# A change to a kernel

A Trainium2 kernel in Tile. Each change is traced through the code before it is run; then its result is given, and at the end why.

## The inputs

From the reference program:

~~~python
D_MODEL = 1024
BATCH = 1
SEQ = 512
DEPTH = 2
GRID_W = 64
CTX_LEN = 256
EPS = 1e-6
ROPE_BASE = 10000.0
ATTN_BLOCK = 128
A_HEADS = 4
A_DK = 128
A_DV = 128
A_WIDTH = A_HEADS * A_DK
HGRN_CHUNK = 16
B_HEADS = 4
B_HALF = 64
B_DV = 2 * B_HALF
B_WIDTH = B_HEADS * B_DV
EVEN_IN = 5 * A_WIDTH + 3 * B_WIDTH
C_HEADS = 16
C_KV_HEADS = 4
C_HEAD_DIM = 64
C_WINDOW = 128
ODD_IN = (C_HEADS + 2 * C_KV_HEADS) * C_HEAD_DIM
N_EXPERTS = 16
N_GROUPS = 4
EXPERTS_PER_GROUP = N_EXPERTS // N_GROUPS
TOP_K = 2
D_EXPERT = 1024
MOE_BLOCK = 128
N_EVEN = (DEPTH + 1) // 2
N_ODD = DEPTH // 2
kernel_name = 'hybrid_hgrn2_diffattn_swa_groupmoe_dit'
F32 = jnp.float32
_drawn_inputs = setup_inputs
def setup_inputs(seed: int = 0) -> dict:
    key = jax.random.key(seed)
    ks = jax.random.split(key, 24)
    d = D_MODEL
    nrm = jax.random.normal
    return {
        'x': nrm(ks[0], (BATCH, SEQ, d), F32),
        'c': nrm(ks[1], (BATCH, d), F32),
        'ctx': nrm(ks[2], (BATCH, CTX_LEN, d), F32),
        'c_ctx': nrm(ks[3], (d,), F32),
        'ada_w': nrm(ks[4], (DEPTH, d, 6 * d), F32) * (0.5 * d ** -0.5),
        'ada_b': nrm(ks[5], (DEPTH, 6 * d), F32) * 0.02,
        'norm_mix_g': 1.0 + 0.02 * nrm(ks[6], (DEPTH, d), F32),
        'norm_ffn_g': 1.0 + 0.02 * nrm(ks[7], (DEPTH, d), F32),
        'even_w_in': nrm(ks[8], (N_EVEN, d, EVEN_IN), F32) * d ** -0.5,
        'even_w_out': nrm(ks[9], (N_EVEN, A_WIDTH + B_WIDTH, d), F32) * (A_WIDTH + B_WIDTH) ** -0.5,
        'hgrn_lb_logits': 0.1 * nrm(ks[10], (DEPTH + 1, 2, A_WIDTH), F32),
        'hgrn_onorm_g': 1.0 + 0.02 * nrm(ks[11], (N_EVEN, A_DV), F32),
        'diff_lambda': 0.1 * nrm(ks[12], (N_EVEN, 4, B_HALF), F32),
        'diff_subln_g': 1.0 + 0.02 * nrm(ks[13], (N_EVEN, B_DV), F32),
        'odd_w_qkv': nrm(ks[14], (N_ODD, d, ODD_IN), F32) * d ** -0.5,
        'odd_w_out': nrm(ks[15], (N_ODD, C_HEADS * C_HEAD_DIM, d), F32) * (C_HEADS * C_HEAD_DIM) ** -0.5,
        'swa_sink': 0.5 * nrm(ks[16], (N_ODD, C_HEADS), F32),
        'router_w': nrm(ks[17], (d, N_EXPERTS), F32) * d ** -0.5,
        'router_b': 0.01 * nrm(ks[18], (N_EXPERTS,), F32),
        'moe_w_gate': nrm(ks[19], (DEPTH, N_EXPERTS, d, D_EXPERT), F32) * d ** -0.5,
        'moe_w_up': nrm(ks[20], (DEPTH, N_EXPERTS, d, D_EXPERT), F32) * d ** -0.5,
        'moe_w_down': nrm(ks[21], (DEPTH, N_EXPERTS, D_EXPERT, d), F32) * D_EXPERT ** -0.5,
        'final_norm_g': 1.0 + 0.02 * nrm(ks[22], (d,), F32),
    }
def setup_inputs(seed=0):
    import zlib
    import numpy as np
    out = dict(_drawn_inputs(seed))
    spreads = {}
    factors = {'norm_mix_g': 2.731,
     'hgrn_lb_logits': 8.0,
     'hgrn_onorm_g': 3.161,
     'diff_subln_g': 3.577,
     'swa_sink': 64.0,
     'final_norm_g': 8.117}
    for name, (base, spread) in spreads.items():
        noise = np.random.default_rng([zlib.crc32(name.encode()), seed]).standard_normal(out[name].shape)
        drawn = base * np.exp(spread * noise) if base else spread * noise
        out[name] = __import__('jax').numpy.asarray(drawn.astype(out[name].dtype))
    for name, factor in factors.items():
        out[name] = (out[name] * factor).astype(out[name].dtype)
    return out
~~~

## The kernel

This version passes the check below. Parts that the changes do not touch are left out, as marked.

~~~python
from contextlib import ExitStack
import numpy as np
import concourse.bass as bass
import concourse.tile as tile
from concourse import mybir
from concourse.bass import ds
FT = mybir.dt.float32
FR = mybir.dt.float32r
BF = mybir.dt.bfloat16
I32 = mybir.dt.int32
U8 = mybir.dt.uint8
AF = mybir.ActivationFunctionType
OP = mybir.AluOpType
AX = mybir.AxisListType
PSUM = bass.MemoryType.PSUM
DRAM = bass.MemoryType.DRAM
D = 1024
SEQ = 512
CTX = 256
NT = 6
NL = 4
EPS = 1e-6
NE = 16
OVMAX = 12
# ... lines 25 to 38 left out
def const_arrays():
# ... lines 40 to 85 left out
    masks = np.concatenate(m, 1).astype(np.float32)
    return np.concatenate(cols, 1).astype(np.float32), masks, off
def body(tc, a):
    nc = tc.nc
    V, S, G, T = nc.vector, nc.scalar, nc.gpsimd, nc.tensor
    off = const_arrays()[2]
    def row_bc(ap, n, offset=0):
        return bass.AP(tensor=ap.tensor, offset=ap.offset + offset, ap=[[0, 128], [1, n]])
    with ExitStack() as top:
        cp = top.enter_context(tc.tile_pool(name="const", bufs=1))
        dp = top.enter_context(tc.tile_pool(name="dram", bufs=1, space=DRAM))
        rawp = top.enter_context(tc.tile_pool(name="raw", bufs=4))
        wp = top.enter_context(tc.tile_pool(name="wp", bufs=5))
        ct = cp.tile([128, a["const"].shape[1]], FT, name="ct")
        S.dma_start(ct[:, :128], a["const"][:, :128])
        def C(k):
            return ct[:, off[k][0]:off[k][0] + off[k][1]]
        ident = C("ident")
        onesb = cp.tile([128, 128], BF, name="onesb")
        V.memset(onesb, 1.0)
        mhalf = cp.tile([128, 8], FT, name="mhalf")
        V.memset(mhalf, -0.5)
# ... lines 108 to 114 stand in the diff
            V.tensor_scalar(v, ss, 1.0 / width, EPS, OP.mult, OP.add)
            r = pool.tile([128, n], FT, name="rr")
            G.tensor_tensor(r, v, mhalf[:, :n], OP.pow)
            return r
        def load_raw(ap, pool=None):
            shape = list(ap.shape)
            n = int(np.prod(shape[1:]))
            raw = (pool or rawp).tile([128, 2048], FT, name="raw")
            v = raw[:, :n]
            if len(shape) == 3:
                v = v.rearrange("p (a b) -> p a b", a=shape[1])
                nc.sync.dma_start(v, ap)
            else:
                v = v.rearrange("p (a b c) -> p a b c", a=shape[1], b=shape[2])
                for i in range(shape[2]):
                    nc.sync.dma_start(v[:, :, i], ap[:, :, i])
            return v
        def split(raw):
            k, n = raw.shape[1], int(np.prod(raw.shape[2:]))
            step = min(k, 1024 // n)
            out = []
            for k0 in range(0, k, step):
                src = raw[:, k0:k0 + step]
                parts = []
                for x in ("wh", "wl"):
                    t = wp.tile([128, 1024], FR, name=x)[:, :step * n]
                    parts.append(t)
                if len(raw.shape) == 4:
                    v = [x.rearrange("p (k a b) -> p k a b", k=step, a=raw.shape[2]) for x in parts]
                else:
                    v = [x.rearrange("p (k a) -> p k a", k=step) for x in parts]
                S.activation(v[0], src, AF.Copy)
                V.tensor_sub(v[1], src, v[0].bitcast(FT))
                f = [x.rearrange("p (k a) -> p k a", k=step) for x in parts]
                out += [(f[0][:, i], f[1][:, i]) for i in range(step)]
            return out
        def finish(gen):
            while True:
                try:
                    next(gen)
                except StopIteration as e:
                    return e.value
        def mm3(o, xh, xl, wh, wl, start, stop):
            T.matmul(o, xh, wh, start=start, stop=False)
            T.matmul(o, xh, wl, start=False, stop=False)
            T.matmul(o, xl, wh, start=False, stop=stop)
        def conditioning():
            with tc.tile_pool(name="cnd", bufs=1) as p, tc.tile_pool(name="cndp", bufs=1, space=PSUM) as pp:
# ... lines 163 to 165 left out
                ps = pp.tile([128, 16], FT, name="ps")
# ... lines 167 to 171 left out
        def ada_group(pool, acc, li, grp, burst=2):
            w = a["ada_w"][li, :, 2048 * grp:2048 * grp + 2048].rearrange("(k p) n -> p k n", p=128)
            p0 = 0 if grp else 64
            gr = pool.tile([128, 512], FT, name="gr", bufs=1)
            br = gr[64 - p0:68 - p0]
            V.memset(gr[p0:p0 + 64], 0.0)
            G.dma_start(br, a["ada_b"][li, 2048 * grp:2048 * grp + 2048].rearrange("(i n) -> i n", i=4))
            if grp != 1:
                g = a["norm_ffn_g" if grp else "norm_mix_g"]
# ... lines 181 to 187 stand in the diff
                    ps = acc()
                if k == 0:
                    for i in range(4):
                        T.matmul(ps[32 * i:32 * i + 32], ident[64 - p0:68 - p0, 64 - p0 + i:65 - p0 + i].to_broadcast([4, 32]), br, start=True, stop=False,
                                 tile_position=(64 - p0, 32 * i))
                raw = raws.pop(0)
# ... lines 194 to 201 stand in the diff
                    elif grp == 1 or burst < 8:
                        S.activation(row, ps, AF.Copy)
                    if k < 7:
                        yield
            src = row if burst < 8 else ps
            if grp != 1:
                if src is ps:
                    S.activation(row[64 - p0:128 - p0], src[64 - p0:128 - p0], AF.Copy)
                V.scalar_tensor_tensor(row[p0:p0 + 64], src[p0:p0 + 64], 1.0, gr[p0:p0 + 64], OP.add, OP.mult)
# ... lines 211 to 214 left out
        def mod_bc(pool, li, part, v, name, bufs=None):
# ... lines 216 to 218 left out
        def normed(wk, x, out=None):
            ss = wk.tile([128, 1], FT, name="ss")
# ... lines 221 to 231 left out
                pt = pp.tile([128, 512], FT, name="acc").rearrange("p (a b) -> p a b", a=4)
# ... lines 233 to 244 left out
        def ada_first(pool, acc, li, burst=2):
            row = yield from ada_group(pool, acc, li, 0, burst)
            pt = acc()
            for b in range(4):
                T.transpose(pt[:, 128 * b:128 * b + 128], row[:, 128 * b:128 * b + 128], ident)
            modT = cp.tile([128, 16, 2], FT, name=f"modT{li}")
            V.tensor_copy(modT.rearrange("p (i b) v -> p i b v", i=4),
                          pt.rearrange("p (b i r) -> p i b r", b=4, i=4)[:, :, :, :2])
            return modT
        def rope(pool, dst, src, t, n):
            def hv(x):
                return x.rearrange("p (n a b c) -> p n a b c", n=n, a=2, b=2)
            cos = C("cos")[:, 64 * t:64 * t + 64]
            sin = C("sin")[:, 64 * t:64 * t + 64].rearrange("p (a b c) -> p a b c", a=2, b=2)
            t1 = pool.tile([128, 64 * n], FT, name="rp1", bufs=1)
            t2 = pool.tile([128, 64 * n], FT, name="rp2", bufs=1)
            V.tensor_mul(t1.rearrange("p (n c) -> p n c", n=n), src.rearrange("p (n c) -> p n c", n=n),
                         cos[:, None, :].to_broadcast([128, n, 64]))
            for b in range(2):
                V.tensor_mul(hv(t2)[:, :, :, b], hv(src)[:, :, :, 1 - b],
                             sin[:, None, :, b].to_broadcast([128, n, 2, 16]))
            V.tensor_add(dst, t1, t2)
        def stacked(pool, q, n):
            qv = q.rearrange("p (n d) -> p n d", n=n)
            qs = pool.tile([128, n, 2, 64], FR, name="qs2")
            S.activation(qs[:, :, 0], qv, AF.Copy)
            V.tensor_sub(qs[:, :, 1], qv, qs[:, :, 0].bitcast(FT))
            return qs.bitcast(FT)
        def doubled(pool, k, n, bufs=None):
            kv = k if len(k.shape) == 3 else k.rearrange("p (n d) -> p n d", n=n)
            kv = kv[:, :, None, :].to_broadcast([128, n, 2, 64])
            kh, kl = (pool.tile([128, n, 2, 64], FR, name=x, bufs=bufs) for x in ("kh2", "kl2"))
# ... lines 277 to 283 stand in the diff
                wc = es.enter_context(tc.tile_pool(name="ec", bufs=2))
# ... lines 285 to 293 stand in the diff
                    return pb.tile([128, 1024], FT, name="big")
                su = ExitStack()
                wu = su.enter_context(tc.tile_pool(name="esu", bufs=1))
                xk = su.enter_context(tc.tile_pool(name="x0", bufs=2))
                lr = wu.tile([24, 128], FT, name="lr", bufs=1)
# ... lines 299 to 308 stand in the diff
                    nc.sync.dma_start(x, x_src(t))
                    xs0.append(x)
                ada = ada_first(wu, acc, 0, 8)
                xT = xk.tile([128, 8, 768], FT, name="xT", bufs=1)
                for t in range(NT):
                    xn = normed(xk, xs0[t], xs0[t])
                    for q in range(2):
                        pt = acc()
                        for i in range(4):
                            T.transpose(pt[:, 128 * i:128 * i + 128], xn[:, 512 * q + 128 * i:512 * q + 128 * i + 128], ident)
# ... lines 319 to 324 left out
                lp = acc()
                T.transpose(lp[:, :24], lr, ident[:24, :24])
                lv = lp[:, :24].rearrange("p (l x) -> p x l", l=3)
                lx = hp.tile([128, 8], FT, name="lx")
                V.tensor_reduce(lx, lv, AX.X, OP.max)
                le = hp.tile([128, 8, 3], FT, name="le")
                V.tensor_tensor(le, lv, lx[:, :, None].to_broadcast([128, 8, 3]), OP.subtract)
                S.activation(le, le, AF.Exp)
                ls = hp.tile([128, 8], FT, name="ls")
                V.tensor_reduce(ls, le, AX.X, OP.add)
                V.reciprocal(ls, ls)
                lb = hp.tile([128, 8], FT, name="lb")
# ... lines 337 to 343 stand in the diff
                V.tensor_reduce(de, dm, AX.X, OP.add)
                S.activation(de, de, AF.Exp)
                nlam = hp.tile([128, 1], FT, name="nlam")
# ... lines 347 to 353 stand in the diff
                        if (k + v) % 2:
                            S.activation(h[:, sl], xT[:, k, sl], AF.Identity, scale=modT[:, 8 + k, v:v + 1], bias=modT[:, k, v:v + 1])
                        else:
# ... lines 357 to 421 stand in the diff
                    V.tensor_scalar(KB, fb, -1.0, 1.0, OP.mult, OP.add)
                    V.tensor_mul(QF, q, ff)
                    V.tensor_mul(QB, q, fb)
                    ks = wk.tile([128, 768], FT, name="ks", tag="km", bufs=1)
# ... lines 426 to 428 left out
                    def halves(key, query):
# ... lines 430 to 443 left out
                        km = wk.tile([128, 768], FT, name="km", tag="km", bufs=1)
# ... lines 445 to 468 left out
                    for K, tot, order in ((KF, tf, (4, 5, 0, 1, 2, 3)), (KB, tb, (5, 4, 3, 2, 1, 0))):
# ... lines 470 to 491 left out
                        st.append(ss_)
                        fill()
                    po = big()
                    for c in (4, 5, 0, 1, 2, 3):
                        sl = slice(128 * c, 128 * c + 128)
                        ops = [(sc[:, c], v[:, c])]
                        if c in st[0]:
                            ops.append((QF[:, sl], st[0][c]))
                        if c in st[1]:
# ... lines 501 to 536 stand in the diff
                        qk = ps[:, :256]
                    return [stacked(wk, qk[:, :128], 2), *doubled(wk, qk[:, 128:], 2)]
                def b_turn(parts, qT, kT, t):
                    sl = slice(128 * t, 128 * t + 128)
                    for m in range(2):
                        pt = acc()
                        for i, x in enumerate(parts):
                            T.transpose(pt[:, 128 * i:128 * i + 128], x[:, m].rearrange("p b d -> p (b d)"), ident)
                        S.activation(qT[:, m, sl], pt[:, :128], AF.Copy)
# ... lines 546 to 564 left out
                    ex = wk.tile([128, 2, 768], FT, name="ex")
# ... lines 566 to 585 left out
                def b_av(at, r, k0, n, vt, y):
                    po = acc()
                    nk = n // 128
                    for i in range(nk):
                        T.matmul(po[:, :128], at[:, 128 * i:128 * i + 128], vt[:, k0 // 128 + i],
                                 start=i == 0, stop=i == nk - 1)
                    o = wk.tile([128, 128], FT, name="ob")
                    S.activation(o, po[:, :128], AF.Copy, scale=r[:, 0:1])
                    sq = wc.tile([128, 128], FT, name="osq", bufs=1)
# ... lines 595 to 633 stand in the diff
                            return
                        if t == 0:
# ... lines 636 to 647 stand in the diff
                            return
                        if t == 0:
# ... lines 650 to 701 stand in the diff
                ws = [x for kh in range(2) for x in split(w_units(kh, cs))]
                for t in range(nt):
                    if t % NL == 0:
                        g1 = wk.tile([128, 512], FT, name="g1")
                        S.dma_start(g1, row_bc(MOD[li], 512, t // NL * 6 * D + 2 * D + 512 * c))
                    x_in(t, cs)
                    ps = acc()
                    for k, (wh, wl) in enumerate(ws):
                        if k % 4 == 0:
                            yh, yl = y_of(wk, t, k // 4)
                        mm3(ps, yh[:, k % 4], yl[:, k % 4], wh, wl, k == 0, k == 7)
                    d = wk.tile([128, 512], FT, name="d", bufs=1)
                    V.tensor_mul(d, ps, g1)
# ... lines 715 to 720 stand in the diff
                hp = es.enter_context(tc.tile_pool(name="qh", bufs=1))
                kk = hp.tile([128, NT, 256], FT, name="kk")
                vt = hp.tile([128, NT, 256], FT, name="vt")
                h1 = tc.alloc_tile_pool(name="h1", bufs=1, side="right")
                hh = h1.tile([128, 8, 768], FR, name="hh")
                hl = h1.tile([128, 8, 768], FR, name="hl")
                def proj(ws, t, pp):
                    ps = pp.tile([128, 512], FT, name="acc")
                    sl = slice(128 * t, 128 * t + 128)
# ... lines 730 to 734 left out
                with tc.tile_pool(name="qpp", bufs=4, space=PSUM) as pp:
                    with tc.tile_pool(name="qc", bufs=2) as wk:
                        ws = weights(2)
# ... lines 738 to 759 left out
                pv = es.enter_context(tc.tile_pool(name="qpv", bufs=1, space=PSUM))
# ... lines 761 to 773 left out
                def acc():
                    return pp.tile([128, 512], FT, name="acc")
# ... lines 776 to 817 left out
                    e = wk.tile([128, 640], FT, name="ex", bufs=8)
# ... lines 819 to 827 left out
                def spread(u):
                    pt = acc()
                    T.transpose(pt[:4, :128], soft[u][1], ident)
                    rt = wk.tile([4, 128], FT, name="rt", bufs=1)
                    S.activation(rt, pt[:4, :128], AF.Copy)
                    pr = acc()
                    for j in range(2):
                        T.matmul(pr[:, 128 * j:128 * j + 128], sel[:, j].rearrange("p a b -> p (a b)"), rt, start=True, stop=True)
# ... lines 836 to 845 stand in the diff
                queries(1)
                for i in range(4):
                    scores(0, i)
                for u in range(4 * NL):
                    G, t = divmod(u, NL)
# ... lines 851 to 853 left out
                    ex = soft[u][2]
                    po = pv.tile([128, 2, 128], FT, name="po")
# ... lines 856 to 884 left out
        def ffn(li, nt, xs, keep, project, after_project, before_loop):
# ... lines 886 to 891 left out
            with ExitStack() as es:
# ... lines 893 to 896 left out
                def acc():
                    return psum.tile([128, 512], FT, name="acc")
# ... lines 899 to 968 left out
                            sg = wk.tile([128, 512], FT, name="sg")
# ... lines 970 to 1031 left out
                with ExitStack() as rs:
# ... lines 1033 to 1064 left out
                        ss = hp.tile([128, 1], FT, name="ss")
# ... lines 1066 to 1077 left out
                    raw2 = tc.alloc_tile_pool(name=f"mr{li}", bufs=NRAW[li], side="right", reuse_waits="tile")
# ... lines 1079 to 1227 left out
                wk = es.enter_context(tc.tile_pool(name=f"mw{li}", bufs=2, reuse_waits="tile"))
# ... lines 1229 to 1241 left out
            def combine(t, wk):
                ys = []
# ... lines 1244 to 1250 left out
                V.tensor_add(xs[t], xs[t], ys[0])
# ... lines 1252 to 1255 left out
        def x_src(t):
            return xv[t] if t < NL else cv[t - NL]
        dbg = a.get("dbg")
        def dump(name, n):
# ... lines 1260 to 1279 stand in the diff
            def f(wk, t, q):
                yh = wk.tile([128, 4, 128], FR, name="yh")
                yl = wk.tile([128, 4, 128], FR, name="yl")
                src = yT[:, 4 * q:4 * q + 4, tiles(t)]
                S.activation(yh, src, AF.Copy)
# ... lines 1285 to 1296 stand in the diff
            yTp.append(tc.alloc_tile_pool(name="yT", bufs=1, side="right"))
            yTp.append(yTp[0].tile([128, 8, 512], FT, name="yT"))
            return yTp[1]
        odd_mixer(xs, combine0, modT1[0], yT_pool)
        w1 = a["odd_w_out"][0].rearrange("(k p) n -> p k n", p=128)
        combine1 = ffn(
            1, NL, xs, keep,
            lambda acc, wk: project_out(1, NL, lambda kh, cs: load_raw(w1[:, 4 * kh:4 * kh + 4, cs]), y_of(yTp[1]), lambda t, cs: None, xs, acc, wk),
            lambda: (dump("x1_1", NL), yTp[0].release()), lambda: None)
        with tc.tile_pool(name="fin", bufs=2) as wk:
            fg = wk.tile([128, D], FT, name="fg", bufs=1)
            S.dma_start(fg, row_bc(a["final_norm_g"], D))
            for t in range(NL):
                combine1(t, wk)
                ss = wk.tile([128, 1], FT, name="fss")
# ... lines 1312 to 1324 left out
    consts, masks, _ = const_arrays()
# ... lines 1326 to 1334 left out
~~~

## The check

Each version is built for the chip and then run in the instruction-level simulator with its race detector on. The run must end, and the outputs must be finite and agree with the reference within bounds. A version can fail by a data race, a semaphore race, a deadlock, NaN or inf, wrong values, a read of memory that it has not written, or a refusal by the build. The simulator fills memory that was never written with NaN and refuses most reads of bytes that still belong to an earlier tile. Tile gives a tile its slot at its first write; tiles of one tag take their slots in the order in which the code first writes them, while other ready work may be reordered; a deadlock over slots is found when the kernel is built.

## Change 1, to the kernel above

~~~diff
--- before.py
+++ after.py
@@ -108,7 +108,7 @@
         nbs = [sum(x[1]) for x in SLOTS]
         YD = dp.tile([(max(nbs) + OVMAX) * 128, D], FT, name="YD")
         YC = dp.tile([NT * 128, D], FT, name="YC")
-        QD = dp.tile([NT * 128, 384], FT, name="QD")
+        FD = dp.tile([128, 5 * 768], FT, name="FD")
         MOD = [dp.tile([2, 6 * D], FT, name=f"MOD{i}") for i in range(2)]
         def rstd_of(pool, ss, n, width):
             v = pool.tile([128, n], FT, name="rv")
@@ -181,7 +181,7 @@
                 for i in range(2):
                     G.dma_start(gr[p0 + 32 * i:p0 + 32 * i + 2], bass.AP(tensor=g.tensor, offset=g.offset + li * D + 512 * i,
                                                                          ap=[[0, 2], [1, 512]]))
-            raws = [load_raw(w[:, k:k + 1]) for k in range(2)]
+            raws = [load_raw(w[:, k:k + 1]) for k in range(min(burst, 4))]
             row = pool.tile([128, 512], FT, name="mrow", bufs=1)
             for k in range(8):
                 if k % burst == 0:
@@ -194,8 +194,9 @@
                 for i in range(4):
                     T.matmul(ps[32 * i:32 * i + 32], cT[:, k], raw[:, 0, 512 * i:512 * i + 512], start=k > 0 and k % burst == 0,
                              stop=k % burst == burst - 1, tile_position=(0, 32 * i))
-                if k < 6:
-                    raws.append(load_raw(w[:, k + 2:k + 3]))
+                ahead = k + min(burst, 4)
+                if ahead < 8:
+                    raws.append(load_raw(w[:, ahead:ahead + 1]))
                 if k % burst == burst - 1:
                     if k > burst:
                         V.tensor_add(row, row, ps)
@@ -277,7 +278,13 @@
             S.activation(kh, kv, AF.Copy)
             V.tensor_sub(kl, kv, kh.bitcast(FT))
             return kh.bitcast(FT), kl.bitcast(FT)
-        def even_mixer(out, modT1, xc_pool):
+        def y_parts(pool, pt, gain):
+            yh = pool.tile([128, 4, 128], FR, name="yh")
+            yl = pool.tile([128, 4, 128], FR, name="yl")
+            S.activation(yh, pt, AF.Copy, scale=gain)
+            V.scalar_tensor_tensor(yl, pt, gain, yh.bitcast(FT), OP.mult, OP.subtract)
+            return yh, yl
+        def even_mixer(modT1, streams):
             w_in = a["even_w_in"][0].rearrange("(k p) n -> p k n", p=128)
             with ExitStack() as es:
                 hp = es.enter_context(tc.tile_pool(name="eh", bufs=1))
@@ -285,9 +292,9 @@
                 h0 = tc.alloc_tile_pool(name="h0", bufs=1, side="right")
                 hh = h0.tile([128, 8, 768], FR, name="hh")
                 hl = h0.tile([128, 8, 768], FR, name="hl")
-                pa = ExitStack()
-                pp = pa.enter_context(tc.tile_pool(name="ep", bufs=4, space=PSUM))
-                pb = pa.enter_context(tc.tile_pool(name="epb", bufs=2, space=PSUM))
+                pq = ExitStack()
+                pp = pq.enter_context(tc.tile_pool(name="fp", bufs=5, space=PSUM))
+                pb = pq.enter_context(tc.tile_pool(name="fpb", bufs=1, space=PSUM))
                 def acc():
                     return pp.tile([128, 512], FT, name="acc")
                 def big():
@@ -299,10 +306,10 @@
                 S.dma_start(lr, a["hgrn_lb_logits"].rearrange("l d (h p) -> (l d h) p", p=128))
                 dl = wu.tile([128, 4, 64], FT, name="dl", bufs=1)
                 S.dma_start(dl.rearrange("p a b -> p (a b)"), row_bc(a["diff_lambda"], 256))
-                og = hp.tile([128, 128], FT, name="og")
-                S.dma_start(og, row_bc(a["hgrn_onorm_g"], 128))
-                sg = hp.tile([128, 128], FT, name="sgn")
-                S.dma_start(sg, row_bc(a["diff_subln_g"], 128))
+                gains = cp.tile([128, 2], FT, name="gains")
+                gr_ = wu.tile([2, 128], FT, name="gr_", bufs=1)
+                S.dma_start(gr_[0:1], a["hgrn_onorm_g"])
+                S.dma_start(gr_[1:2], a["diff_subln_g"])
                 xs0 = []
                 for t in range(NT):
                     x = xk.tile([128, D], FT, name="x", bufs=NT)
@@ -337,7 +344,9 @@
                 V.tensor_mul(lb, le[:, :, 0], ls)
                 oml = hp.tile([128, 8], FT, name="oml")
                 V.tensor_scalar(oml, lb, -1.0, 1.0, OP.mult, OP.add)
-                V.tensor_scalar(sg, sg, 0.8, None, OP.mult)
+                T.transpose(lp[:, 32:34], gr_, ident[:2, :2])
+                V.tensor_copy(gains, lp[:, 32:34])
+                V.tensor_scalar(gains[:, 1:2], gains[:, 1:2], 0.8, None, OP.mult)
                 dm = wu.tile([128, 2, 64], FT, name="dm", bufs=1)
                 V.tensor_mul(dm, dl[:, 0::2], dl[:, 1::2])
                 de = hp.tile([128, 2], FT, name="de")
@@ -347,7 +356,17 @@
                 V.tensor_sub(nlam, de[:, 1:2], de[:, 0:1])
                 V.tensor_scalar(nlam, nlam, 1.0, 0.2, OP.mult, OP.subtract)
                 modT = finish(ada)
-                ws0 = split(load_raw(w_in[:, :, 0:128]))
+                def b_weights(h):
+                    ws = []
+                    for kh in range(2):
+                        ap = w_in[:, 4 * kh:4 * kh + 4, 2560:4096].rearrange("p k (s c) -> p k s c", s=3)
+                        ws += split(load_raw(ap[:, :, :, 128 * h:128 * h + 128]))
+                    return ws
+                def b_product(ps, k, t, wh, wl):
+                    sl = slice(128 * t, 128 * t + 128)
+                    mm3(ps[:, :384], hh[:, k, sl], hl[:, k, sl], wh, wl, k == 0, k == 7)
+                wsb = {0: b_weights(0)}
+                first = [acc() for _ in range(4)]
                 for k in range(8):
                     h = xk.tile([128, 768], FT, name="hx")
                     for v, sl in ((0, slice(0, 512)), (1, slice(512, 768))):
@@ -357,65 +376,67 @@
                             V.tensor_scalar(h[:, sl], xT[:, k, sl], modT[:, 8 + k, v:v + 1], modT[:, k, v:v + 1], OP.mult, OP.add)
                     S.activation(hh[:, k], h, AF.Copy)
                     V.tensor_sub(hl[:, k], h, hh[:, k].bitcast(FT))
+                    for t, ps in enumerate(first):
+                        b_product(ps, k, t, *wsb[0][k])
                 su.close()
-                def out_norm(o, gain, y):
-                    sq = wc.tile([128, 128], FT, name="osq", bufs=1)
-                    ss = wc.tile([128, NT], FT, name="oss")
-                    for t in range(NT):
-                        S.activation(sq, o[:, t], AF.Square, accum_out=ss[:, t:t + 1])
-                    r = rstd_of(wc, ss, NT, 128)
-                    V.tensor_mul(y, o, r[:, :, None].to_broadcast([128, NT, 128]))
-                    V.tensor_mul(y, y, gain)
+                w_out = a["even_w_out"][0].rearrange("(k p) n -> p k n", p=128)
                 def store_y(y, col):
                     G.dma_start(YC[:, col:col + 128].rearrange("(t p) c -> p t c", p=128), y)
-                def a_proj(h, out):
-                    f = []
+                def a_proj(h, out, wk, spill=False):
+                    if not spill:
+                        out.extend(wk.tile([128, 768], FT, name=n) for n in ("f0", "f1", "f2"))
                     for m in range(3):
-                        ws = split(load_raw(w_in[:, :, 512 * m + 128 * h:512 * m + 128 * h + 128])) if h + m else ws0
-                        fx = wk.tile([128, 768], FT, name=f"f{m}")
-                        f.append(fx)
-                        halves = [slice(384 * s, 384 * s + 384) for s in range(2)]
-                        if h + m == 0:
-                            pss = [acc()[:, :384] for _ in range(2)]
+                        ws = split(load_raw(w_in[:, :, 512 * m + 128 * h:512 * m + 128 * h + 128]))
+                        for s in range(2):
+                            sl = slice(384 * s, 384 * s + 384)
+                            ps = acc()[:, :384]
                             for k, (wh, wl) in enumerate(ws):
-                                for ps, sl in zip(pss, halves):
-                                    mm3(ps, wh, wl, hh[:, k, sl], hl[:, k, sl], k == 0, k == 7)
-                        for s, sl in enumerate(halves):
-                            if h + m:
-                                ps = acc()[:, :384]
-                                for k, (wh, wl) in enumerate(ws):
-                                    mm3(ps, wh, wl, hh[:, k, sl], hl[:, k, sl], k == 0, k == 7)
-                            else:
-                                ps = pss[s]
+                                mm3(ps, wh, wl, hh[:, k, sl], hl[:, k, sl], k == 0, k == 7)
                             yield
-                            S.activation(fx[:, sl], ps, AF.Sigmoid)
+                            f = wk.tile([128, 384], FT, name="sp") if spill else out[m][:, sl]
+                            S.activation(f, ps, AF.Sigmoid)
                             if m == 0:
-                                V.scalar_tensor_tensor(fx[:, sl], ps, 128.0 ** -0.5, fx[:, sl], OP.mult, OP.mult)
+                                V.scalar_tensor_tensor(f, ps, 128.0 ** -0.5, f, OP.mult, OP.mult)
                             else:
                                 i = 4 * (m - 1) + h
-                                V.tensor_scalar(fx[:, sl], fx[:, sl], oml[:, i:i + 1], lb[:, i:i + 1], OP.mult, OP.add)
+                                V.tensor_scalar(f, f, oml[:, i:i + 1], lb[:, i:i + 1], OP.mult, OP.add)
+                            if spill:
+                                G.dma_start(FD[:, 768 * m + 384 * s:768 * m + 384 * s + 384], f)
                     ws = []
                     for kh in range(2):
                         ap = w_in[:, 4 * kh:4 * kh + 4, 1536:2560].rearrange("p k (s c) -> p k s c", s=2)
                         ws += split(load_raw(ap[:, :, :, 128 * h:128 * h + 128]))
-                    v = wk.tile([128, NT, 128], FT, name="iv")
-                    g = wk.tile([128, NT, 128], FT, name="gv")
+                    if not spill:
+                        out.extend(wk.tile([128, NT, 128], FT, name=n) for n in ("iv", "gv"))
                     for t in range(NT):
                         ps = acc()
                         sl = slice(128 * t, 128 * t + 128)
                         for k, (wh, wl) in enumerate(ws):
                             mm3(ps[:, :256], hh[:, k, sl], hl[:, k, sl], wh, wl, k == 0, k == 7)
                         yield
-                        S.activation(v[:, t], ps[:, :128], AF.Copy)
-                        S.activation(g[:, t], ps[:, 128:256], AF.Sigmoid)
-                        V.tensor_mul(g[:, t], g[:, t], ps[:, 128:256])
-                    V.tensor_mul(g, g, og[:, None, :].to_broadcast([128, NT, 128]))
-                    out.extend([f[0], f[1], f[2], v, g])
+                        if spill:
+                            x = wk.tile([128, 384], FT, name="sp")
+                            v, g = x[:, :128], x[:, 128:256]
+                        else:
+                            v, g = out[3][:, t], out[4][:, t]
+                        S.activation(v, ps[:, :128], AF.Copy)
+                        S.activation(g, ps[:, 128:256], AF.Sigmoid)
+                        V.tensor_mul(g, g, ps[:, 128:256])
+                        if spill:
+                            G.dma_start(FD[:, 2304 + 256 * t:2560 + 256 * t], x[:, :256])
+                def a_fetch(out, wk):
+                    out.extend(wk.tile([128, 768], FT, name=n) for n in ("f0", "f1", "f2"))
+                    out.extend(wk.tile([128, NT, 128], FT, name=n) for n in ("iv", "gv"))
+                    for i, x in enumerate(out):
+                        if i < 3:
+                            S.dma_start(x, FD[:, 768 * i:768 * i + 768])
+                        else:
+                            S.dma_start(x, FD[:, 2304:].rearrange("p (t s c) -> p s t c", s=2, c=128)[:, i - 3])
                 def level_ap(ar, plane, h, c=None):
                     base = ar[:, plane, 64 * (c or 0):64 * (c or 0) + 1]
                     dims = [[2 * h, (384 if c is None else 32) // h], [768 + h, 2], [1, h]]
                     return bass.AP(tensor=ar.tensor, offset=base.offset, ap=[list(ar.ap[0])] + dims)
-                def hgrn(h, q, ff, fb, v, g, fill):
+                def hgrn(h, q, ff, fb, v, g, y, fill, wk):
                     ar = wk.tile([128, 4, 768], FT, name="ar", bufs=1)
                     KF, KB, QB, QF = (ar[:, i] for i in range(4))
                     V.tensor_scalar(KF, ff, -1.0, 1.0, OP.mult, OP.add)
@@ -501,36 +522,17 @@
                             ops.append((QB[:, sl], st[1][c]))
                         for i, (l, r) in enumerate(ops):
                             T.matmul(po[:, sl], l, r, start=i == 0, stop=i == len(ops) - 1)
-                    y = wc.tile([128, NT, 128], FT, name="ya", bufs=1)
-                    out_norm(po[:, :768].rearrange("p (c t) -> p c t", c=NT), g, y)
-                    store_y(y, 128 * h)
-                def b_weights(h):
-                    ws = []
-                    for kh in range(2):
-                        ap = w_in[:, 4 * kh:4 * kh + 4, 2560:4096].rearrange("p k (s c) -> p k s c", s=3)
-                        ws += split(load_raw(ap[:, :, :, 128 * h:128 * h + 128]))
-                    return ws
-                def b_proj(ws, t):
-                    ps = acc()
-                    sl = slice(128 * t, 128 * t + 128)
-                    for k, (wh, wl) in enumerate(ws):
-                        mm3(ps[:, :384], hh[:, k, sl], hl[:, k, sl], wh, wl, k == 0, k == 7)
-                    return ps
-                def b_early():
-                    ws = b_weights(0)
+                    o = po[:, :768].rearrange("p (c t) -> p c t", c=NT)
+                    sq = wc.tile([128, 128], FT, name="osq", bufs=1)
+                    ss = wc.tile([128, NT], FT, name="oss")
                     for t in range(NT):
-                        ps = b_proj(ws, t)
-                        yield
-                        x = wk.tile([128, 384], FT, name="bq")
-                        if t < NL:
-                            S.activation(x[:, 256:], ps[:, 256:384], AF.Copy)
-                            rope(wk, x[:, :256], ps[:, :256], t, 4)
-                        else:
-                            S.activation(x, ps[:, :384], AF.Copy)
-                        G.dma_start(QD[128 * t:128 * t + 128, :], x)
-                def b_parts(ps, vt, t, rotated):
+                        S.activation(sq, o[:, t], AF.Square, accum_out=ss[:, t:t + 1])
+                    r = rstd_of(wc, ss, NT, 128)
+                    for t in range(NT):
+                        V.scalar_tensor_tensor(y[:, t], o[:, t], r[:, t:t + 1], g[:, t], OP.mult, OP.mult)
+                def b_parts(ps, vt, t):
                     S.activation(vt[:, t], ps[:, 256:384], AF.Copy)
-                    if t < NL and not rotated:
+                    if t < NL:
                         qk = wk.tile([128, 256], FT, name="qk", bufs=1)
                         rope(wk, qk, ps[:, :256], t, 4)
                     else:
@@ -595,39 +597,32 @@
                     ss = wk.tile([128, 1], FT, name="oss")
                     S.activation(sq, o, AF.Square, accum_out=ss)
                     rs = rstd_of(wk, ss, 1, 128)
-                    V.scalar_tensor_tensor(y, o, rs[:, 0:1], sg, OP.mult, OP.mult)
-                with tc.tile_pool(name="ea", bufs=2, reuse_waits="tile") as wk:
-                    nxt = []
-                    finish(a_proj(0, nxt))
-                    masks = hp.tile([128, 6, 64], U8, name="masks")
-                    S.dma_start(ct[:, 128:], a["const"][:, 128:])
-                    mf = wk.tile([128, 384], FT, name="mf", tag="km", bufs=1)
-                    S.dma_start(mf, a["masks"])
-                    V.tensor_copy(masks.rearrange("p a b -> p (a b)"), mf)
-                    id64 = hp.tile([128, 64], FT, name="id64")
-                    V.tensor_add(id64, ident[:, :64], ident[:, 64:])
-                    z = wk.tile([128, 256], FT, name="z", bufs=1)
-                    G.memset(z, 0.0)
-                    for i in range(min(nbs), max(nbs) + OVMAX):
-                        G.dma_start(YD[128 * i:128 * i + 128, :].rearrange("p (a b) -> p a b", a=4), z[:, None, :].to_broadcast([128, 4, 256]))
-                    for h in range(4):
-                        cur, nxt = nxt, []
-                        gen = a_proj(h + 1, nxt) if h < 3 else b_early()
-                        def fill():
-                            next(gen, None)
-                        hgrn(h, *cur, fill)
-                        finish(gen)
-                pa.close()
-                pp = es.enter_context(tc.tile_pool(name="fp", bufs=5, space=PSUM))
-                pb = es.enter_context(tc.tile_pool(name="fpb", bufs=1, space=PSUM))
+                    V.tensor_scalar(y, o, rs[:, 0:1], None, OP.mult)
+                def b_out(xs, x_in, acc, wo):
+                    ws = [split(load_raw(w_out[:, 4:8, 512 * c:512 * c + 512])) for c in range(2)]
+                    for t in range(NT):
+                        if t % NL == 0:
+                            g1 = wo.tile([128, D], FT, name="g1", bufs=1)
+                            S.dma_start(g1, row_bc(MOD[0], D, t // NL * 6 * D + 2 * D))
+                        yr = wo.tile([128, 512], FT, name="yr")
+                        S.dma_start(yr, YC[128 * t:128 * t + 128, 512:])
+                        x_in(t)
+                        pt = acc().rearrange("p (a b) -> p a b", a=4)
+                        for i in range(4):
+                            T.transpose(pt[:, i], yr[:, 128 * i:128 * i + 128], ident)
+                        yh, yl = y_parts(wo, pt, gains[:, 1:2])
+                        for c in range(2):
+                            ps = acc()
+                            for k, (wh, wl) in enumerate(ws[c]):
+                                mm3(ps, yh[:, k], yl[:, k], wh, wl, k == 0, k == 3)
+                            yield
+                            cs = slice(512 * c, 512 * c + 512)
+                            d = wo.tile([128, 512], FT, name="d", bufs=1)
+                            V.tensor_mul(d, ps, g1[:, cs])
+                            V.tensor_add(xs[t][:, cs], d, xs[t][:, cs])
                 with tc.tile_pool(name="eb", bufs=2, reuse_waits="tile") as wk:
-                    wsb, vts, qTs, kTs, parts, ys = {}, {}, {}, {}, {}, {}
+                    vts, qTs, kTs, parts, ys = {}, {}, {}, {}, {}
                     last = 4 * NT
-                    def ada_all():
-                        for grp in (1, 2):
-                            yield from ada_group(wk, acc, 0, grp)
-                        modT1.append((yield from ada_first(wk, acc, 1)))
-                    ada = ada_all()
                     def proj(j):
                         h, t = divmod(j, NT)
                         if j >= last:
@@ -636,12 +631,13 @@
                             if h:
                                 wsb[h] = b_weights(h)
                             vts[h] = wk.tile([128, NT, 128], FT, name="bv")
-                        if h:
-                            ps = b_proj(wsb[h], t)
+                        if j < 4:
+                            ps = first[j]
                         else:
-                            ps = wk.tile([128, 384], FT, name="bq", tag="ex")
-                            S.dma_start(ps, QD[128 * t:128 * t + 128, :])
-                        parts[j] = b_parts(ps, vts[h], t, h == 0)
+                            ps = acc()
+                            for k, w in enumerate(wsb[h]):
+                                b_product(ps, k, t, *w)
+                        parts[j] = b_parts(ps, vts[h], t)
                     def turn(j):
                         h, t = divmod(j, NT)
                         if j >= last:
@@ -650,52 +646,72 @@
                             qTs[h] = wk.tile([128, 2, 768], FR, name="qT")
                             kTs[h] = wk.tile([128, 2, 2, 768], FR, name="kT")
                         b_turn(parts.pop(j), qTs[h], kTs[h], t)
+                    z = wk.tile([128, 256], FT, name="z", bufs=1)
+                    G.memset(z, 0.0)
+                    for i in range(min(nbs), max(nbs) + OVMAX):
+                        G.dma_start(YD[128 * i:128 * i + 128, :].rearrange("p (a b) -> p a b", a=4), z[:, None, :].to_broadcast([128, 4, 256]))
                     proj(0)
                     for j in range(1, NT + 1):
                         proj(j)
                         turn(j - 1)
-                        next(ada, None)
+                    gen = a_proj(0, None, wk, True)
                     nxt = b_scores(qTs[0], kTs[0], 0)
                     for j in range(last):
                         h, t = divmod(j, NT)
                         if t == 0:
                             ys[h] = wc.tile([128, NT, 128], FT, name="ya", bufs=1)
-                        if j == last - 7:
-                            h0.release()
-                            xc_pool()
-                            yp = tc.alloc_tile_pool(name="yp", bufs=1, side="right")
-                            yT = yp.tile([128, 8, 768], FT, name="yT")
-                            out.extend([yp, yT])
-                            yrp = tc.alloc_tile_pool(name="yrp", bufs=2, side="right")
-                        if j == last - 1:
-                            finish(ada)
                         at = b_at(*nxt)
                         turn(j + NT)
                         if j + 1 < last:
                             h_, t_ = divmod(j + 1, NT)
                             nxt = b_scores(qTs[h_], kTs[h_], t_)
-                        if t < NT - 1:
+                        if j + NT + 1 >= last:
+                            next(gen, None)
+                            next(gen, None)
+                        elif t < NT - 1:
                             proj(j + NT + 1)
-                        if h == 3:
-                            next(ada, None)
-                            yr = yrp.tile([128, 896], FT, name="yr")
-                            S.dma_start(yr, YC[128 * t:128 * t + 128, :896])
-                            for q, n in ((0, 4), (1, 3)):
-                                pt = acc()
-                                for i in range(n):
-                                    T.transpose(pt[:, 128 * i:128 * i + 128], yr[:, 512 * q + 128 * i:512 * q + 128 * i + 128], ident)
-                                S.activation(yT[:, 4 * q:4 * q + n, 128 * t:128 * t + 128],
-                                             pt[:, :128 * n].rearrange("p (a b) -> p a b", a=n), AF.Copy)
                         b_av(*at, vts[h], ys[h][:, t])
                         if t == NT - 1:
                             proj(j + NT + 1)
-                            if h < 3:
-                                store_y(ys[h], 512 + 128 * h)
-                        if h == 3:
-                            pt = acc()
-                            T.transpose(pt[:, :128], ys[h][:, t], ident)
-                            V.tensor_copy(yT[:, 7, 128 * t:128 * t + 128], pt[:, :128])
-                    yrp.release()
+                            store_y(ys[h], 512 + 128 * h)
+                    finish(gen)
+                pq.close()
+                pp = es.enter_context(tc.tile_pool(name="ep", bufs=4, space=PSUM))
+                pb = es.enter_context(tc.tile_pool(name="epb", bufs=2, space=PSUM))
+                with tc.tile_pool(name="ea", bufs=2, reuse_waits="tile") as wk:
+                    masks = hp.tile([128, 6, 64], U8, name="masks")
+                    mf = wk.tile([128, 384], FT, name="mf", tag="km", bufs=1)
+                    S.dma_start(mf, a["masks"])
+                    V.tensor_copy(masks.rearrange("p a b -> p (a b)"), mf)
+                    id64 = hp.tile([128, 64], FT, name="id64")
+                    V.tensor_add(id64, ident[:, :64], ident[:, 64:])
+                    def ada_all():
+                        for grp in (1, 2):
+                            yield from ada_group(wk, acc, 0, grp)
+                        modT1.append((yield from ada_first(wk, acc, 1)))
+                    ada = ada_all()
+                    nxt = []
+                    a_fetch(nxt, wk)
+                    for h in range(4):
+                        cur, nxt = nxt, []
+                        if h < 3:
+                            y = wc.tile([128, NT, 128], FT, name="ya", bufs=1)
+                            gen = a_proj(h + 1, nxt, wk)
+                        else:
+                            finish(ada)
+                            h0.release()
+                            xs, x_in = streams()
+                            wo = tc.alloc_tile_pool(name="wo", bufs=2, side="right")
+                            y = wo.tile([128, NT, 128], FT, name="y3", bufs=1)
+                            gen = b_out(xs, x_in, acc, wo)
+                        def fill():
+                            next(gen, None)
+                            next(ada, None)
+                        hgrn(h, *cur, y, fill, wk)
+                        if h < 3:
+                            store_y(y, 128 * h)
+                        finish(gen)
+                return wo, y, gains
         def project_out(li, nt, w_units, y_of, x_in, xs, acc, wk):
             for c in range(2):
                 cs = slice(512 * c, 512 * c + 512)
@@ -715,6 +731,34 @@
                     V.tensor_add(xs[t][:, cs], d, xs[t][:, cs])
                     if c:
                         yield t
+        def a_out(wo, y3, gain, xs, acc, wk):
+            w = a["even_w_out"][0].rearrange("(k p) n -> p k n", p=128)
+            ws = [split(load_raw(w[:, :4, 512 * c:512 * c + 512])) for c in range(2)]
+            def begin(t):
+                yr = wo.tile([128, 512], FT, name="yr")
+                S.dma_start(yr[:, :384], YC[128 * t:128 * t + 128, :384])
+                pt = acc().rearrange("p (a b) -> p a b", a=4)
+                for i in range(3):
+                    T.transpose(pt[:, i], yr[:, 128 * i:128 * i + 128], ident)
+                T.transpose(pt[:, 3], y3[:, t], ident)
+                return y_parts(wk, pt, gain)
+            nxt = begin(0)
+            for t in range(NT):
+                yh, yl = nxt
+                if t + 1 < NT:
+                    nxt = begin(t + 1)
+                if t % NL == 0:
+                    g1 = wo.tile([128, D], FT, name="g1", bufs=1)
+                    S.dma_start(g1, row_bc(MOD[0], D, t // NL * 6 * D + 2 * D))
+                for c in range(2):
+                    cs = slice(512 * c, 512 * c + 512)
+                    ps = acc()
+                    for k, (wh, wl) in enumerate(ws[c]):
+                        mm3(ps, yh[:, k], yl[:, k], wh, wl, k == 0, k == 3)
+                    d = wk.tile([128, 512], FT, name="d", bufs=1)
+                    V.tensor_mul(d, ps, g1[:, cs])
+                    V.tensor_add(xs[t][:, cs], d, xs[t][:, cs])
+                yield t
         def odd_mixer(xs, combine, modT, yT_pool):
             w = a["odd_w_qkv"][0].rearrange("(k p) n -> p k n", p=128)
             with ExitStack() as es:
@@ -836,10 +880,7 @@
                     rb = wk.tile([128, 256], FT, name="rb", bufs=1)
                     S.activation(rb, pr[:, :256], AF.Copy)
                     return rb
-                def ada_all():
-                    for grp in (1, 2):
-                        yield from ada_group(wk, acc, 1, grp)
-                ada = ada_all()
+                ada = ada_group(wk, acc, 1, 2)
                 keys(0, 0)
                 keys(0, 1)
                 queries(0)
@@ -1260,20 +1301,17 @@
             if dbg is not None and name in dbg:
                 for t in range(n):
                     nc.sync.dma_start(dbg[name][128 * t:128 * t + 128, :], xs[t])
-        modT1, y0, xcp, yTp, raws = [], [], [], [], []
+        modT1, xcp, yTp = [], [], []
         xs = [None] * NT
-        def xc_pool():
+        def streams():
+            xp = tc.alloc_tile_pool(name="xs", bufs=1, side="right")
+            top.callback(xp.release)
             xcp.append(tc.alloc_tile_pool(name="xc", bufs=1, side="right"))
-            for t in range(NL, NT):
-                xs[t] = xcp[0].tile([128, D], FT, name=f"xs{t}")
-        even_mixer(y0, modT1, xc_pool)
-        yp, yT0 = y0
-        xp = top.enter_context(tc.tile_pool(name="xs", bufs=1))
-        for t in range(NL):
-            xs[t] = xp.tile([128, D], FT, name=f"xs{t}")
+            for t in range(NT):
+                xs[t] = (xp if t < NL else xcp[0]).tile([128, D], FT, name=f"xs{t}")
+            return xs, lambda t: S.dma_start(xs[t], x_src(t))
+        wo, y3, gains = even_mixer(modT1, streams)
         keep = top.enter_context(tc.tile_pool(name="keep", bufs=1))
-        def x_in0(t, cs):
-            S.dma_start(xs[t][:, cs], x_src(t)[:, cs])
         def tiles(t):
             return slice(128 * t, 128 * t + 128)
         def y_of(yT):
@@ -1285,12 +1323,8 @@
                 V.tensor_sub(yl, src, yh.bitcast(FT))
                 return yh, yl
             return f
-        w0 = a["even_w_out"][0].rearrange("(k p) n -> p k n", p=128)
-        combine0 = ffn(
-            0, NT, xs, keep,
-            lambda acc, wk: project_out(0, NT, lambda kh, cs: load_raw(w0[:, 4 * kh:4 * kh + 4, cs]),
-                                        y_of(yT0), x_in0, xs, acc, wk),
-            lambda: (dump("x1_0", NT), yp.release()), lambda: None)
+        combine0 = ffn(0, NT, xs, keep, lambda acc, wk: a_out(wo, y3, gains[:, 0:1], xs, acc, wk),
+                       lambda: (dump("x1_0", NT), wo.release()), lambda: None)
         def yT_pool():
             dump("x2_0", NT)
             xcp[0].release()
~~~

### Trace

1. Hunks in order.
 - DRAM `QD` becomes `FD` [128, 3840].
 - `ada_group` prefetches `min(burst, 4)` raws and loads `k + min(burst, 4)` ahead.
 - `y_parts` is new, and `even_mixer` takes `streams`.
 - PSUM pools at the start are now fp (5 banks) and fpb (1 x 3 banks).
 - `og` and `sgn` give way to `gains` [128, 2], made by a transpose into `lp[:, 32:34]`.
 - `wsb[0]` and four `first` accumulators run inside the k loop.
 - `a_proj` gains `spill` into `FD`, and `a_fetch` reads it back.
 - `hgrn` takes `y` and `wk`, and its norm is inlined.
 - `b_early` and the `QD` path go. `b_parts` ropes every latent tile.
 - `b_out` is new. The old `ea` block, with its constant and mask loads, is removed.
 - Block eb now comes first. Block ea follows with a mask load, `ada_all` and `b_out` at h = 3.
 - `a_out` is new.
 - In `odd_mixer`, `ada_all` becomes `ada_group(wk, acc, 1, 2)`.
 - The tail allocates xs, xc and wo on the right side.

2. Raw prefetch. Does burst 8 exceed the four "raw" slots? Four are loaded for k = 0..3. At k = 0 one is popped and used by matmuls, then `ahead` = 4 is loaded into the slot it frees. At k = 3 `ahead` = 7, and at k = 4 it is 8, so nothing is loaded. Eight loads, eight pops. For burst 2 the numbers are the old ones: two up front, `k + 2`, last at k = 5.

3. Gains. `gr_` has both rows written by the two S queue loads. The transpose of [2, 128] with `ident[:2, :2]` gives [128, 2], matching `lp[:, 32:34]`. By the Trainium skill's PSUM page a first-matmul flag clears written bits and not data, so the earlier `lp[:, :24]` values are not destroyed. `V.tensor_copy(gains, ...)` is an fp32 read of PSUM by VectorE, which is legal. `onorm` is column 0 and `subln` times 0.8 is column 1. `a_out` gets `gains[:, 0:1]` and `b_out` uses `gains[:, 1:2]`, so the columns agree.

4. Weight slots and `first`. `b_weights(0)` gives raws [128, 4, 3, 128], n = 384, step = min(4, 1024 // 384) = 2. That makes 2 tiles per half, 4 per tag against `bufs=5`. `wsb[0]` has 8 pairs, one for each k. For each k, four tiles t = 0..3 get three matmuls, with start at k = 0 and stop at k = 7. Four banks of five are held. `proj(0)` and `proj(1)` read `first[0]` and `first[1]`, and `turn(0)` takes the fifth bank. `turn(1)` can take the bank of `first[0]`, whose readers come earlier. `proj(4)` and `proj(5)` compute from `wsb[0]`, still in its slots.

5. Spill of head 0. `gen` advances only when `j + 7 >= 24`, that is j = 17..23. The last real projection is `proj(23)` at j = 16, so `wsb[3]` is finished with. The generator has 6 yields in the m loop and 6 in the t loop, 12 in all, against 14 calls plus `finish(gen)`. Columns written are 768m + 384s up to 2304, then 2304 + 256t up to 3840, which is the full width. `a_fetch` views the tail as (t s c) and selects s = 0 for `iv` and 1 for `gv`, matching `v, g = x[:, :128], x[:, 128:256]`. These are tracked DRAM tiles, so the reads wait for the writes.

6. New operands. `y_parts` has ACT read PSUM with a [128, 1] scale and write SBUF. V then takes one PSUM tensor and one SBUF tensor, within the one-PSUM-tensor limit. The inlined norm reads `o` from PSUM with `r[:, t:t + 1]` and `g[:, t]` in SBUF, which is also allowed.

7. Right side at h = 3. `finish(ada)` precedes `h0.release()`, and `a_proj(3)` was finished at the end of h = 2, so no later reader of `hh` and `hl` is printed. Then xs, xc and wo are allocated in stack order, and wo is released before xc. `b_out` writes each `xs[t]` in full by `x_in(t)` before the `tensor_add`. `YC[:, 512:]` has all four `store_y` calls before it. The total space of ea cannot be formed, because `hgrn` tiles are partly left out.

8. Removed block, constants. The constant tile is `ct`. The printed start writes only `S.dma_start(ct[:, :128], a["const"][:, :128])`, which covers `ident`. The removed ea block held `S.dma_start(ct[:, 128:], a["const"][:, 128:])`. Is it added anywhere? The new ea block has only `S.dma_start(mf, a["masks"])`. The eb block has the `z` memset and the YD fills. The setup loads `lr`, `dl`, `gr_` and `x`. None of the added lines writes `ct`.

9. Who reads those columns? `b_parts` at t = 0 runs `rope(wk, qk, ps[:, :256], t, 4)`, since the test is now just `t < NL`. `rope` reads `C("cos")[:, 64 * t:64 * t + 64]` and `C("sin")`. `ident` fills columns 0..127, so cos and sin lie at 128 or beyond. `proj(0)` therefore multiplies by bytes of `ct` that nothing printed wrote. Could an unprinted line write them? Those lines are the same in both versions, and the old version did this load itself; a second one would have been redundant. No printed line closes this.

10. Removed group in `odd_mixer`. The old code ran groups 1 and 2 for layer 1. The new one runs only group 2. Even `ada_all` runs groups 1 and 2 for layer 0 and `ada_first(wk, acc, 1)`, which is group 0 of layer 1. Group 1 covers columns 2048..4095 of `MOD[1]`. `project_out` with li = 1 reads `row_bc(MOD[li], 512, ... + 2 * D + 512 * c)`, columns 2048..3071. No printed call writes them now. This is a second unwritten read, met much later.

11. Weighing. Slots, banks, the spill layout and the gains close on their lines. The unwritten `ct[:, 128:]` is read on every schedule by the first `rope` of `proj(0)`, and the layer-1 group 1 gate is the second fault. Never-written memory holds NaN here, so NaN would follow in q and k, but the first event is the read itself. The forecast is a failure by reading memory that was never written, first at the cos and sin tables.

Verdict before the run: it reads memory that it has not written, or goes out of bounds (chance of passing: 4 in 100).

### Result

The version read memory that it had not written, or went out of bounds.

~~~text
RuntimeError: Attempt to read data for sbuf tensor ct_66 (id: 6) accessed memory that's uninitialized
~~~

## Trying a fix

Steps 8 and 9 found it: `ct_66` is `ct`, its unwritten bytes `ct[:, 128:]`, first read by `rope` in `proj(0)`. The load must return before that call. Step 10's slip, layer 1's group 1, is mended too: `MOD[1]` needs columns 2048..4095.

~~~diff
--- before.py
+++ after.py
@@ -647,4 +647,5 @@
                             kTs[h] = wk.tile([128, 2, 2, 768], FR, name="kT")
                         b_turn(parts.pop(j), qTs[h], kTs[h], t)
+                    S.dma_start(ct[:, 128:], a["const"][:, 128:])
                     z = wk.tile([128, 256], FT, name="z", bufs=1)
                     G.memset(z, 0.0)
@@ -881,5 +882,8 @@
                     S.activation(rb, pr[:, :256], AF.Copy)
                     return rb
-                ada = ada_group(wk, acc, 1, 2)
+                def ada_all():
+                    for grp in (1, 2):
+                        yield from ada_group(wk, acc, 1, grp)
+                ada = ada_all()
                 keys(0, 0)
                 keys(0, 1)
~~~

The load writes all columns from 128 on before the first `rope`, so Tile makes the cos and sin reads wait. The restored generator has the group order that the left-out steps of `odd_mixer` served before. Neither edit adds a tile. What remains is a fault hidden behind the first read: the reordered `eb` and `ea` blocks, the `FD` spill or the right-side stack. The traced counts there hold, so a pass is more likely. Chance of passing: 80 in 100.

The patched version passed the check.

The run confirms that both edits together pass; it was not made on a chip. The load cures the `ct` fault: the first `rope` now has a write to wait for. The forecast's "Neither edit adds a tile" is false: the restored group makes its own `gr`, `mrow`, `raw` and accumulator tiles, though under tags that group 2 uses already. No run tested the group 1 hunk alone, and it gives up the shorter generator. Printed lines show a reader only for columns 2048..3071 of `MOD[1]`; that 3072..4095 are needed, and how the generator is stepped, rests on left-out lines. The load could also stand before `first`.

## Why change 1 failed

The deciding rule is the checker's: a VectorE read of SBUF bytes that were never written is refused. Tile derives waits from writes that the code contains and cannot supply one that is missing. Before the change, the old "ea" block loaded the rest of the constants ahead of the first rope.

The second fault is also a missing write: a gate that `project_out` reads needs its group to have been computed first. The old generator over groups 1 and 2 supplied it.

A chip has no such check. By the code, it would rotate q and k with whatever bytes SBUF held there, so its results would be wrong too (not run).

The trace in hindsight. Steps 8 and 9 decided it: the deleted `ct[:, 128:]` load, then the first `rope`. Step 9 argued about unprinted lines from redundancy; the result settles that doubt for `ct`.

Step 1 is false in saying that the tail allocates `wo`: `even_mixer` does, after it calls `streams()` for xs and xc. Step 4 is false in "`turn(0)` takes the fifth bank", which counts one bank too few. `b_turn` calls `acc()` for each of `m in range(2)`, so `turn(0)` needs two: the fifth bank and already that of `first[0]`, whose readers in `proj(0)` come earlier. The forecast's "The traced counts there hold" is therefore false for this count, though the conclusion that the banks suffice stands.

Step 10 named a second fault, the missing layer 1 group 1, columns 2048 to 4095 of `MOD[1]`. The patched version does not have it, since it restores `for grp in (1, 2)`. The failing run stopped before reaching it, so its effect was not run. The lines that store `MOD` are left out.

To carry over. When a block is removed or phases are reordered, list every load the old block held, including the later part of a tile whose first columns are loaded elsewhere, and find each one's new writer ahead of its first reader. Do the same for each group dropped from a generator that fills a table in pieces.
